# A change to a kernel

A Trainium2 kernel in Tile for eight cores. Each change is traced through the code before it is run; then its result is given, and at the end why.

## The inputs

From the reference program:

~~~python
D_MODEL = 2048
BATCH = 1
SEQ = 128
DEPTH = 1
DEC_BATCH = 1
DEC_SEQ = 256
PAST_LEN = 128
GRID_W = 64
D_MIX = D_MODEL
D_A = D_MIX // 2
D_B = D_MIX - D_A
HEAD_A = 64
H_A = D_A // HEAD_A
CHUNK = 128
H_B = 8
HEAD_B = D_B // H_B
LORA_W = 64
LORA_A = 64
N_SHIFT = 4 * D_A + 2 * LORA_W + 2 * LORA_A
P_IN = N_SHIFT + 2 * D_B
PK_HEADS = 8
D_KEY = 256
HALF_KEY = D_KEY // 2
N_KEYS = 128
N_EXPERTS = N_KEYS * N_KEYS
TOPK = 16
TOKEN_BLOCK = 128
EPS = 1e-6
GN_EPS = 64e-5
kernel_name = "hybrid_rwkv7_chunkgmlp_peer_diffusion_step"
F32 = jnp.float32
_drawn_inputs = setup_float32
def setup_float32(seed: int = 0) -> dict:
    key = jax.random.key(0)
    ks = jax.random.split(key, 40)
    nrm = lambda i, shape, s: jax.random.normal(ks[i], shape, F32) * s
    D = D_MODEL
    return {
        'x_prompt': nrm(0, (BATCH, SEQ, D), 1.0),
        'x_sample': nrm(1, (DEC_BATCH, DEC_SEQ, D), 1.0),
        'c': nrm(2, (DEC_BATCH, D), 1.0),
        'state_fwd': nrm(3, (DEC_BATCH, DEPTH, H_A, HEAD_A, HEAD_A), 0.5),
        'state_bwd': nrm(4, (DEC_BATCH, DEPTH, H_A, HEAD_A, HEAD_A), 0.5),
        'c_ctx': nrm(5, (D,), 1.0),
        'w_ada': nrm(6, (DEPTH, D, 6 * D), 0.5 * D ** -0.5),
        'b_ada': nrm(7, (DEPTH, 6 * D), 0.02),
        'g_pre1': 1.0 + nrm(8, (DEPTH, D), 0.02),
        'g_post1': 1.0 + nrm(9, (DEPTH, D), 0.02),
        'g_pre2': 1.0 + nrm(10, (DEPTH, D), 0.02),
        'g_post2': 1.0 + nrm(11, (DEPTH, D), 0.02),
        'w_in': nrm(12, (DEPTH, D, P_IN), D ** -0.5),
        'mu_shift': jax.random.uniform(ks[13], (DEPTH, N_SHIFT), F32),
        'w0': nrm(14, (DEPTH, 2, D_A), 0.5),
        'w2': nrm(15, (DEPTH, 2, LORA_W, D_A), 0.1),
        'a0': nrm(16, (DEPTH, 2, D_A), 0.3),
        'a2': nrm(17, (DEPTH, 2, LORA_A, D_A), 0.5 * LORA_A ** -0.5),
        'k_k': 0.85 + nrm(18, (DEPTH, D_A), 0.05),
        'k_a': 1.0 + nrm(19, (DEPTH, D_A), 0.05),
        'r_k': nrm(20, (DEPTH, H_A, HEAD_A), 0.1),
        'ln_x_w': 1.0 + nrm(21, (DEPTH, D_A), 0.02),
        'ln_x_b': nrm(22, (DEPTH, D_A), 0.02),
        'ln_v_w': 1.0 + nrm(23, (DEPTH, D_B), 0.02),
        'ln_v_b': nrm(24, (DEPTH, D_B), 0.02),
        'w_s': nrm(25, (DEPTH, H_B, CHUNK, CHUNK), CHUNK ** -0.5),
        'b_s': 1.0 + nrm(26, (DEPTH, H_B, CHUNK), 0.02),
        'w_out': nrm(27, (DEPTH, D_MIX, D), D_MIX ** -0.5),
        'w_query': nrm(28, (DEPTH, D, PK_HEADS * D_KEY), D ** -0.5),
        'sub_keys': nrm(29, (DEPTH, 2, PK_HEADS, N_KEYS, HALF_KEY), HALF_KEY ** -0.5),
        'expert_u': nrm(30, (DEPTH, N_EXPERTS, D), D ** -0.5),
        'expert_v': nrm(31, (DEPTH, N_EXPERTS, D), D ** -0.5),
    }
def setup_float32(seed=0):
    import zlib
    import numpy as np
    out = dict(_drawn_inputs(seed))
    spreads = {}
    factors = {'state_fwd': 4.32,
     'state_bwd': 3.625,
     'g_post2': 8.0,
     'ln_x_w': 3.137,
     'ln_x_b': 3.403,
     'ln_v_w': 3.161,
     'ln_v_b': 3.412,
     'b_s': 3.206}
    for name, (base, spread) in spreads.items():
        noise = np.random.default_rng([zlib.crc32(name.encode()), seed]).standard_normal(out[name].shape)
        drawn = base * np.exp(spread * noise) if base else spread * noise
        out[name] = jnp.asarray(drawn.astype(out[name].dtype))
    for name, factor in factors.items():
        out[name] = (out[name] * factor).astype(out[name].dtype)
    return out
def setup_inputs():
    return {k: jnp.asarray(v).astype(jnp.bfloat16) for k, v in setup_float32(0).items()}
~~~

## The kernel

This version passes the check below. Parts that the changes do not touch are left out, as marked.

~~~python
import math
from contextlib import ExitStack
from concourse import mybir
import concourse.bass as bass
from concourse.masks import make_identity
from concourse.kernels.custom_comms.mesh import (
    tile_mesh_allgather_device,
    tile_mesh_alltoall_device,
    tile_mesh_reducescatter_device,
)
BF = mybir.dt.bfloat16
F16 = mybir.dt.float16
F32 = mybir.dt.float32
FR = mybir.dt.float32r
U32 = mybir.dt.uint32
ACT = mybir.ActivationFunctionType
OP = mybir.AluOpType
AX = mybir.AxisListType
RG = [list(range(8))]
X8 = ("core_a", "core_b", "hbm")
C0 = math.exp(-0.5)
DBG = None
N1, N2 = 3, 13
GM = True
# ... lines 25 to 40 left out
def kernel(tc, ins, outs):
# ... lines 42 to 45 left out
        def __init__(self, e):
            self.e = e
        def __getattr__(self, name):
            f = getattr(self.e, name)
            def call(*a, **k):
                i = f(*a, **k)
                tail[self.e] = i
                if pinned[0]:
                    tc.keep_in_program_order(i)
                return i
            return call
    V, S, G, PE, D = Pinned(nc.vector), Pinned(nc.scalar), Pinned(nc.gpsimd), Pinned(nc.tensor), nc.sync
    pid = nc.sync.partition_id()
    pv = nc.vector.partition_id()
    def dump(name, ap):
        if DBG is not None:
            DBG(name, ap)
    def pin(i):
        return i
    def mm(out, lhsT, rhs, start=True, stop=True):
        return pin(PE.matmul(out, lhsT=lhsT, rhs=rhs, start=start, stop=stop))
    def act(out, in_, func, **k):
        return pin(S.activation(out, in_, func, **k))
    def tt(e, out, a, b, op):
        return pin(e.tensor_tensor(out, a, b, op=op))
    hist = []
    SYNC = mybir.DependencyInfo(mybir.DependencyClass.Sync, mybir.DependencyReason.DATA)
    def load(out, in_, depth=2):
        i = D.dma_start(out=out, in_=in_)
        if len(hist) >= depth:
            tc.add_manual_dep(i.ins, hist[-depth], SYNC)
        hist.append(i.ins.name)
        return i
    with tc.sbuf_pool(name="per", bufs=1) as P:
        I16 = P.tile([128, 128], F16, name="I16")
        IB = P.tile([128, 128], BF, name="IB")
        I32 = P.tile([128, 128], F32, name="I32")
# ... lines 83 to 85 left out
        onesB = P.tile([128, 128], BF, name="onesB")
        V.memset(onesB[:], 1.0)
        epsc = P.tile([128, 4], F32, name="epsc")
# ... lines 89 to 91 left out
        prm = P.tile([128, 40], F32, name="prm")
        xoT = P.tile([128, 16, 48], F32, name="xoT")
        am2 = P.tile([128, 8, 16], F32, name="am2")
        wq = P.tile([128, 16, 256], BF, name="wq")
        skT = P.tile([128, 2, 128], F32, name="skT")
        ysend = P.tile([128, 2, 8, 48], F16, name="ysend")
        yrecv = P.tile([128, 2, 8, 48], F16, name="yrecv")
        x1 = P.tile([128, 16, 48], F32, name="x1")
        h2h = P.tile([128, 16, 48], F16, name="h2h")
        h2l = P.tile([128, 16, 48], F16, name="h2l")
        sall = P.tile([128, 8, 128], BF, name="sall")
        p2 = tc.sbuf_pool(name="p2", bufs=1)
        Q = p2.__enter__()
        stT = Q.tile([128, 2, 64], F32, name="stT")
        wsT = Q.tile([128, 128], BF, name="wsT")
        bias2 = Q.tile([128, 128], F32, name="bias2")
        w2s = Q.tile([128, 128], BF, name="w2s")
        a2s = Q.tile([128, 128], BF, name="a2s")
        EP = Q.tile([128, 2, 3, 129], F32, name="EP")
        EN = Q.tile([128, 2, 3, 129], F32, name="EN")
        AR = Q.tile([128, 2, 3, 2, 128], FR, name="AR")
        BK = Q.tile([128, 2, 3, 2, 128], FR, name="BK")
        BT = Q.tile([128, 2, 3, 2, 128], F16, name="BT")
        Vt = Q.tile([128, 3, 128], F16, name="Vt")
        sg = Q.tile([128, 384], F32, name="sg")
        bn = Q.tile([128, 384], F32, name="bn")
        sbds = {}
        for d in range(2):
            for st_ in range(2):
                sbds[d, st_] = Q.tile([128, 128], FR, name=f"sbd{d}{st_}")
                G.memset(sbds[d, st_][:].bitcast(F32), 0.0)
        MK = Q.tile([128, 2, 512], F16, name="MK")
# ... lines 124 to 128 left out
        bo32 = Q.tile([128, 128], F32, name="bo32")
# ... lines 130 to 132 left out
        bor = Q.tile([128, 128], FR, name="bor")
        V.tensor_copy(bor[:], bo32[:])
        bo2 = Q.tile([128, 2], FR, name="bo2")
        V.tensor_copy(bo2[:], bo32[:, 0:128:64])
        onesr = Q.tile([128, 2], FR, name="onesr")
        V.tensor_copy(onesr[:], epsc[:, 1:2].to_broadcast([128, 2]))
        RP1 = tc.sbuf_pool(name="ring1", bufs=1, side="right")
        RR1 = RP1.__enter__()
        nring = [0]
        def ring():
            n = nring[0]
            nring[0] += 1
            if n < 12 or (n - 12) % 21 >= 15:
                return RR1.tile([128, 2048], BF, name="w4a", bufs=6)
            if (n - 12) % 21 < 4:
                return RR2.tile([128, 2048], BF, name="w4b", bufs=4)
            return RR.tile([128, 2048], BF, name="w4", bufs=11)
        wpp = tc.sbuf_pool(name="wp", bufs=1, side="right")
        WP = wpp.__enter__()
        pa2 = tc.sbuf_pool(name="pa2", bufs=1)
        A2 = pa2.__enter__()
        psap = tc.psum_pool(name="psa", bufs=1)
        psa = psap.__enter__()
        zps = A2.tile([128, 4, 6, 66], F32, name="zps")
        zpp = A2.tile([128, 4, 130], F32, name="zpp")
        lps = A2.tile([128, 2, 6, 66], F32, name="lps")
        lpp = A2.tile([128, 2, 130], F32, name="lpp")
        Pt = A2.tile([128, 2, 388], F32, name="Pt")
        rowsA = A2.tile([32, 128], BF, name="rowsA")
        rows = A2.tile([32, 128], BF, name="rows")
        for x in (rowsA, rows, zps, zpp, lps, lpp, Pt):
            G.memset(x[:], 0.0)
        a1p = tc.sbuf_pool(name="pa1", bufs=1)
        A = a1p.__enter__()
        D2 = nc.scalar
        pa_ = nc.scalar.partition_id()
        xt = A.tile([128, 3, 2048], BF, name="xt")
        xhT = A.tile([128, 16, 384], F32, name="xhT")
        hT = A2.tile([128, 16, 384], F16, name="hT")
        wl = A.tile([128, 16, 256], BF, name="wl")
        wz = [ring() for _ in range(6)]
        for t in range(2):
            load(xt[:, t, :], ins["x_sample"][0, t * 128 : (t + 1) * 128, :])
        load(xt[:, 2, :], ins["x_prompt"][0, :, :])
        cc = A.tile([32, 128], BF, name="cc")
        D2.dma_start(out=cc[0:16, :], in_=ins["c"][0, :].rearrange("(k p) -> k p", p=128))
        D2.dma_start(out=cc[16:32, :], in_=ins["c_ctx"][:].rearrange("(k p) -> k p", p=128))
        wad = []
        def load_wada(g):
            wad.append(WP.tile([128, 16, 2, 256], BF, name="wad", bufs=1))
            for kk in range(2):
                for m in range(2):
                    col = (2 * g + m) * 2048
                    load(wad[g][:, kk * 8 : kk * 8 + 8, m, :], ins["w_ada"][0, kk * 1024 : (kk + 1) * 1024, col : col + 2048]
                        .rearrange("(k p) c -> p k c", p=128)[:, :, bass.ds(pid * 256, 256)],
                    )
# ... lines 189 to 192 left out
        for kk in range(2):
            load(wl[:, kk * 8 : kk * 8 + 8, :], ins["w_in"][0, kk * 1024 : (kk + 1) * 1024, 4096:4352].rearrange("(k p) c -> p k c", p=128))
        load(w2s[:], ins["w2"][0, :, :, :].rearrange("d r c -> (d r) c"))
        load(a2s[:], ins["a2"][0, :, :, :].rearrange("d r c -> (d r) c"))
        ZO = [1, 0, 2, 5, 4, 3]
        ZC = [0, 1024, 2048, 3072, 4352, 5376]
# ... lines 199 to 211 left out
        wsr = A2.tile([128, 128], BF, name="wsr")
        bsr = A2.tile([1, 128], BF, name="bsr")
        str_ = A2.tile([128, 2, 64], BF, name="str_")
        skr = A2.tile([128, 2, 128], BF, name="skr")
        for i in ZO:
            if i == 4:
                load(wsr[:], ins["w_s"][0, 0, :, :])
                load(bsr[:], ins["b_s"][0, :, :])
                load(str_[:, 0, :], ins["state_fwd"][0, 0, :, :, :].rearrange("h v k -> (h v) k"))
                load(str_[:, 1, :], ins["state_bwd"][0, 0, :, :, :].rearrange("h v k -> (h v) k"))
                load(skr[:], ins["sub_keys"][0, :, 0, :, :].rearrange("a k c -> k a c"))
            for kk in range(2):
                for r0, n, src in smalls[:3]:
                    D.dma_start(out=rows[r0 : r0 + n, :], in_=src)
                smalls = smalls[3:]
                load(wz[ZO.index(i)][:, kk * 1024 : kk * 1024 + 1024].rearrange("p (k c) -> p k c", c=128), ins["w_in"][0, kk * 1024 : (kk + 1) * 1024, ZC[i] : ZC[i] + 1024].rearrange("(k p) c -> p k c", p=128)[:, :, bass.ds(pid * 128, 128)],
                )
        tpk = dict(name="tp", tag="tp", bufs=1)
        c32 = A.tile([32, 128], F32, name="c32")
        th = A.tile([32, 128], F32, name="th")
        act(th[:], cc[:], ACT.Tanh, scale=0.5)
        V.scalar_tensor_tensor(c32[:], th[:], 1.0, cc[:], op0=OP.add, op1=OP.mult)
        chl = A.tile([32, 2, 128], F16, name="chl")
# ... lines 235 to 237 left out
        pt = psa.tile([128, 1024], F16, **tpk)
        for h in range(2):
            PE.transpose(pt[:, h * 32 : h * 32 + 32], chl[:, h, :], I16[0:32, 0:32])
        csT = A2.tile([128, 64], F16, name="csT")
        V.tensor_copy(csT[:], pt[:, 0:64])
        prmA = A2.tile([128, 16], F32, name="prmA")
        pt = psa.tile([128, 1024], BF, **tpk)
        PE.transpose(pt[:, 0:32], rowsA[:], IB[0:32, 0:32])
        V.tensor_copy(prmA[:, 0:14], pt[:, 0:14])
        modmm = [None]
        def modvec(g):
            pm = psa.tile([128, 512], F32, name="pm", tag="pm")
            for m in range(2):
                for j in range(2):
                    for k in range(16):
                        modmm[0] = mm(pm[:, (m * 2 + j) * 4 : (m * 2 + j) * 4 + 4], wad[g][:, k, m, j * 128 : (j + 1) * 128], csT[:, k::16], start=(k == 0), stop=(k == 15))
            ms = A2.tile([128, 4, 4], F32, name="ms", bufs=2)
            V.tensor_copy(ms[:], pm[:, 0:16].rearrange("p (a b) -> p a b", a=4))
            mo = A2.tile([128, 4, 2], F32, name="mo", bufs=3)
            tt(V, mo[:], ms[:, :, 0:2], ms[:, :, 2:4], OP.add)
            bap = prmA[:, 0:12].rearrange("p (j m) -> p m j", j=2)[:, 2 * g : 2 * g + 2, :]
            tt(V, mo[:].rearrange("p (m j) v -> p m j v", m=2), mo[:].rearrange("p (m j) v -> p m j v", m=2), bap.unsqueeze(3).to_broadcast([128, 2, 2, 2]), OP.add)
            return mo
        mo0 = modvec(0)
        m1 = A.tile([128, 8], F32, name="m1")
# ... lines 263 to 266 left out
        am1 = A2.tile([128, 8, 8], F32, name="am1")
        tile_mesh_allgather_device(tc, am1[:], m1[:], "R p f -> S p R f", replica_groups=RG)
        load_wada(1)
        wo = []
        def load_wo(c):
            w = ring()
            c_ = (c + 8) % 16
            load(w[:], ins["w_out"][0, c_ * 128 : (c_ + 1) * 128, :])
            wo.append((c_, w))
        ssx = A.tile([128, 3], F32, name="ssx")
        rsx = A.tile([128, 3], F32, name="rsx")
        rhi = A.tile([128, 3], F16, name="rhi")
        rh32 = A.tile([128, 3], F32, name="rh32")
        rlo = A.tile([128, 3], F32, name="rlo")
        dg = A.tile([128, 3, 2, 128], F16, name="dg")
        for t in range(3):
            c1 = slice(t, t + 1)
            sqj = A.tile([128, 2048], BF, name="sqj", bufs=2)
            if t == 1:
                V.tensor_tensor_reduce(sqj[:], xt[:, t, :], xt[:, t, :], 1.0, 0.0, OP.mult, OP.add, ssx[:, c1])
            else:
                act(sqj[:], xt[:, t, :], ACT.Square, accum_out=ssx[:, c1])
            V.tensor_scalar(ssx[:, c1], ssx[:, c1], 1.0 / 2048, 1e-6, op0=OP.mult, op1=OP.add)
            tt(G, rsx[:, c1], ssx[:, c1], epsc[:, 2:3], OP.pow)
# ... lines 291 to 295 left out
        with tc.psum_pool(name="psx", bufs=2) as psx:
            for t in range(3):
              with tc.issue_after(modmm[0].ins) if t else ExitStack():
                for kq in range(4):
                    px = psx.tile([128, 512], F32, name="px", bufs=4)
# ... lines 301 to 307 left out
                    else:
                        act(dst, px[:].rearrange("p (k c) -> p k c", k=4), ACT.Copy)
        HE = "VAVAGVAVVAVAGVAVVAVAGVAVVAVAVVAV"
        for k in range(16):
# ... lines 312 to 317 left out
                    (V if e == "V" else G).tensor_scalar(hT[:, k, c0:c1], xhT[:, k, c0:c1], gs, sh, op0=OP.mult, op1=OP.add)
                else:
                    act(hT[:, k, c0:c1], xhT[:, k, c0:c1], ACT.Identity, scale=gs, bias=sh)
        hO = A.tile([128, 16, 48], F16, name="hO")
# ... lines 322 to 324 left out
        def params():
            pt = psa.tile([128, 1024], BF, **tpk)
            PE.transpose(pt[:, 0:32], rows[:], IB[0:32, 0:32])
            V.tensor_copy(prm[:, 0:24], pt[:, 0:24])
            V.tensor_scalar(mu[:, :, 0], prm[:, 0:6], -1.0, 1.0, op0=OP.mult, op1=OP.add)
            V.tensor_scalar(mu[:, :, 1], prm[:, 0:6], 0.25, None, op0=OP.mult)
            V.tensor_scalar(mu[:, :, 2], prm[:, 0:6], 0.5, None, op0=OP.mult)
            V.tensor_scalar(hb[:], prm[:, 6:10], 0.5, None, op0=OP.mult)
            V.tensor_scalar(ka[:, 0:1], prm[:, 11:12], 0.5, None, op0=OP.mult)
            V.tensor_scalar(ka[:, 1:2], prm[:, 11:12], -0.5, 1.0, op0=OP.mult, op1=OP.add)
        mu = A2.tile([128, 6, 3], F32, name="mu")
        hb = A2.tile([128, 4], F32, name="hb")
        ka = A2.tile([128, 2], F32, name="ka")
        lzm = A2.tile([128, 2, 48], F32, name="lzm")
        def zmm(pz, i, k0=0, k1=16):
            for k in range(k0, k1):
                mm(pz[:, 0:384], wz[ZO.index(i)][:, k * 128 : (k + 1) * 128], hT[:, k, :], start=(k == 0), stop=(k == 15))
        def evac(pz, i):
            t1 = A.tile([128, 384], F32, name="t1", bufs=2)
            act(zps[:, i, 1:5, 1:65], pz[:, 0:256].rearrange("p (a b) -> p a b", a=4), ACT.Copy)
            act(zpp[:, i, 1:129], pz[:, 256:384], ACT.Copy)
            act(t1[:], pz[:, 0:384], ACT.Copy, scale=mu[:, i, 0:1])
            return t1
        def shift(e, zs, zp, o4, op_):
            tt(e, o4, zs[:, 1:5, 0:64], zs[:, 1:5, 2:66], OP.add)
            tt(e, op_, zp[:, 0:128], zp[:, 2:130], OP.add)
            tt(e, o4, o4, zs[:, 0:4, 1:65], OP.add)
            tt(e, o4, o4, zs[:, 2:6, 1:65], OP.add)
        def mix(e, out, t1, zs, zp, i):
            sh4 = A.tile([128, 4, 64], F32, name="sh4", bufs=2)
            shp = A.tile([128, 128], F32, name="shp", bufs=2)
            shift(e, zs, zp, sh4[:], shp[:])
            if e is G:
                sm = A.tile([128, 384], F32, name="sm")
                G.tensor_scalar(sm[:, 0:256], sh4[:].rearrange("p a b -> p (a b)"), mu[:, i, 1:2], None, op0=OP.mult)
                G.tensor_scalar(sm[:, 256:384], shp[:], mu[:, i, 2:3], None, op0=OP.mult)
                tt(G, out[:], sm[:], t1[:], OP.add)
                return
            e.scalar_tensor_tensor(out[:, 256:384], shp[:], mu[:, i, 2:3], t1[:, 256:384], op0=OP.mult, op1=OP.add)
            e.scalar_tensor_tensor(out[:, 0:256], sh4[:].rearrange("p a b -> p (a b)"), mu[:, i, 1:2], t1[:, 0:256], op0=OP.mult, op1=OP.add)
        pszp = tc.psum_pool(name="psz", bufs=1)
        psz = pszp.__enter__()
        bank = lambda n, dt=F32: psz.tile([128, 512 if dt == F32 else 1024], dt, name=n)
        pzt = lambda: psz.tile([128, 512], F32, name="pz", bufs=3)
# ... lines 369 to 372 left out
        pl = psa.tile([128, 512], F32, name="pm", tag="pm")
# ... lines 374 to 378 left out
        A = B0 = b0p.__enter__()
        za = A.tile([128, 4, 384], F32, name="za")
        ug = A.tile([128, 384], F32, name="ug")
        gv = A.tile([128, 384], F32, name="gv")
        tha = A.tile([128, 2, 384], F32, name="tha")
        lz = A.tile([128, 8, 2, 48], F32, name="lz")
        zl = A.tile([128, 384], F32, name="zl")
        lt = A.tile([128, 2, 384], F32, name="lt")
        tl = A.tile([128, 384], F16, name="tl")
        la = A.tile([128, 384], F16, name="la")
        t1k = evac(zk, 1)
        act(lzm[:], pl[:, 0:96].rearrange("p (a f) -> p a f", a=2), ACT.Copy)
        tile_mesh_allgather_device(tc, lz[:].rearrange("p r a f -> p r (a f)"), lzm[:].rearrange("p a f -> p (a f)"), "R p f -> S p R f", replica_groups=RG)
        mix(V, za[:, 1, :], t1k, zps[:, 1], zpp[:, 1], 1)
        kk = B0.tile([128, 384], F32, name="kk")
        ksq = B0.tile([128, 384], FR, name="ksq")
        kn = B0.tile([128, 6], F32, name="kn")
        kr = B0.tile([128, 6], F32, name="kr")
        kb = B0.tile([128, 3, 2, 64], F32, name="kb")
        kkh = B0.tile([128, 384], F32, name="kkh")
        kka = B0.tile([128, 2, 384], F32, name="kka")
        kd = B0.tile([128, 2, 384], F32, name="kd")
        V.tensor_scalar(kk[:], za[:, 1, :], prm[:, 10:11], None, op0=OP.mult)
        act(ksq[:], kk[:], ACT.Square)
        zr = pzt()
        zmm(zr, 0, 0, 10)
        pk = bank("pst")
        for n in range(3):
            mm(pk[:, 2 * n : 2 * n + 2], ksq[:, n * 128 : (n + 1) * 128], bo2[:])
        zmm(zr, 0, 10, 16)
        V.tensor_scalar(kn[:], pk[:, 0:6], 1e-24, None, op0=OP.max)
        tt(G, kr[:], kn[:], epsc[:, 2:3].to_broadcast([128, 6]), OP.pow)
        t1r = evac(zr, 0)
        mix(V, za[:, 0, :], t1r, zps[:, 0], zpp[:, 0], 0)
        zv = pzt()
        zmm(zv, 2)
        V.tensor_copy(kb[:], kr[:].rearrange("p (n h) -> p n h", n=3).unsqueeze(3).to_broadcast([128, 3, 2, 64]))
        pkk = bank("psp")
        for n in range(3):
            PE.transpose(pkk[:, n * 128 : (n + 1) * 128], kb[:, n].rearrange("p h c -> p (h c)"), I32[:])
        tt(V, kk[:], kk[:], pkk[:, 0:384], OP.mult)
        for a in range(2):
            act(lps[:, a, 1:5, 1:65].rearrange("p r (q f) -> p r q f", q=2), lz[:, :, a, 0:32].rearrange("p (r q) f -> p r q f", q=2), ACT.Copy)
            act(lpp[:, a, 1:129].rearrange("p (r f) -> p r f", f=16), lz[:, :, a, 32:48], ACT.Copy)
            act(lt[:, a, 0:256].rearrange("p (r c) -> p r c", c=64), lps[:, a, 1:5, 1:65], ACT.Copy, scale=mu[:, 4 + a, 0:1])
            act(lt[:, a, 256:384], lpp[:, a, 1:129], ACT.Copy, scale=mu[:, 4 + a, 0:1])
        mix(V, zl, lt[:, 0, :], lps[:, 0], lpp[:, 0], 4)
        mix(G, la, lt[:, 1, :], lps[:, 1], lpp[:, 1], 5)
        act(tl[:], zl[:], ACT.Tanh)
        zg_ = pzt()
        zmm(zg_, 5, 0, 4)
        thw = A.tile([128, 2, 384], F32, name="thw")
        Pc = A.tile([128, 2, 3, 129], F32, name="Pc")
        pw = [bank("pst"), bank("pvt")]
        for d in range(2):
            s = slice(d * 64, d * 64 + 64)
            mm(pw[d][:, 0:384], w2s[s, :], tl[s, :])
            act(thw[:, d, :], pw[d][:, 0:384], ACT.Tanh, scale=0.5, bias=hb[:, d : d + 1])
        zmm(zg_, 5, 4, 16)
        G.tensor_scalar(kkh[:], kk[:], 0.5, None, op0=OP.mult)
        t1v = evac(zv, 2)
        pt = psa.tile([128, 1024], BF, **tpk)
        for d in range(2):
            for h in range(2):
                s = slice(h * 64, h * 64 + 64)
                PE.transpose(pt[s, d * 64 : d * 64 + 64], str_[s, d, :], IB[s, s])
        act(stT[:], pt[:, 0:128].rearrange("p (a b) -> p a b", a=2), ACT.Copy)
        pt = psa.tile([128, 1024], BF, **tpk)
        PE.transpose(pt[:, 0:128], wsr[:], IB[:])
        for h in range(2):
            PE.transpose(pt[:, 128 + h * 128 : 256 + h * 128], skr[:, h, :], IB[:])
        act(wsT[:], pt[:, 0:128], ACT.Copy)
        act(skT[:], pt[:, 128:384].rearrange("p (a b) -> p a b", a=2), ACT.Copy)
# ... lines 452 to 455 left out
        for d in range(2):
            s = slice(d * 64, d * 64 + 64)
            pw = bank("pst" if d == 0 else "psp")
            mm(pw[:, 0:384], a2s[s, :], la[s, :])
            act(tha[:, d, :], pw[:, 0:384], ACT.Tanh, scale=0.5, bias=hb[:, 2 + d : 3 + d])
# ... lines 461 to 463 left out
        act(gv[:], zg_[:, 0:384], ACT.Gelu_apprx_tanh)
        gvr = B0.tile([128, 384], FR, name="gvr", tag="ksq")
        gsr = B0.tile([128, 384], FR, name="gsr", tag="zl")
        act(gvr[:], gv[:], ACT.Copy)
        act(gsr[:], gv[:], ACT.Square)
        zu_ = pzt()
        zmm(zu_, 4)
        pb = psa.tile([128, 512], F32, name="pm", tag="pm")
        mm(pb[:, 0:128], onesB[:], wsT[:])
        mm(pb[:, 128:256], onesB[0:1, :], bsr[:])
        bst = A.tile([128, 128], F32, name="bst")
        act(bst[:], pb[:, 128:256], ACT.Copy)
        V.scalar_tensor_tensor(bias2[:], pb[:, 0:128], prm[:, 16:17], bst[:], op0=OP.mult, op1=OP.add)
# ... lines 477 to 483 left out
        for d in range(2):
# ... lines 485 to 489 left out
            V.scalar_tensor_tensor(AR[:, d, :, 0, :], c3(kk[:]), -1.0, Ea, op0=OP.mult, op1=OP.mult)
            tt(G, AR[:, d, :, 1, :], c3(za[:, 0, :]), Er, OP.mult)
            tt(V, BK[:, d, :, 0, :], c3(kka[:, d, :]), Eb, OP.mult)
            tt(V, kd[:, d, :], kd[:, d, :], za[:, 1, :], OP.mult)
            tt(V, BK[:, d, :, 1, :], c3(kd[:, d, :]), Eb, OP.mult)
        for d in range(2):
            if d == 1:
                pst = psa.tile([128, 512], F32, name="pm", tag="pm")
                for t in range(3):
                    mm(pst[:, t * 2 : t * 2 + 2], gvr[:, t * 128 : (t + 1) * 128], onesr[:])
                    mm(pst[:, 6 + t * 2 : 8 + t * 2], gsr[:, t * 128 : (t + 1) * 128], onesr[:])
                stm = B0.tile([128, 12], F32, name="stm")
                V.tensor_copy(stm[:], pst[:, 0:12])
                mo1 = modvec(1)
                load_wada(2)
            for n in range(3):
                for h in range(2):
                    s = slice(h * 64, h * 64 + 64)
                    pg = bank(("pst", "pvt", "psp")[gi % 3])
                    gi += 1
                    mm(pg[:, 0:256], BK[s, d, n, 0, :], AR[s, d, n].rearrange("p q c -> p (q c)"))
                    mm(pg[:, 256:512], BK[s, d, n, 1, :], AR[s, d, n].rearrange("p q c -> p (q c)"))
                    g = Q.tile([128, 512], F16, name=f"G{d}{n}{h}")
                    if h == 0 or n == 2:
                        tt(V, g[:], pg[:], MK[:, d, :], OP.mult)
                    else:
                        gt = B0.tile([128, 512], F32, name="gt", tag=("Pc", "lz")[gi % 2])
                        act(gt[:], pg[:], ACT.Copy)
                        tt(G, g[:], gt[:], MK[:, d, :], OP.mult)
                    Gm[d, n, h] = g
        act(ug[:], zu_[:, 0:384], ACT.Gelu_apprx_tanh)
        t1g = evac(zq_, 3)
        sta = B0.tile([128, 8, 12], F32, name="sta")
        tile_mesh_allgather_device(tc, sta[:], stm[:], "R p f -> S p R f", replica_groups=RG)
# ... lines 524 to 527 left out
        mix(V, za[:, 2, :], t1v, zps[:, 2], zpp[:, 2], 2)
        Pm = {}
        if True:
            units = [(d, n) for n in range(3) for d in range(2)]
            L = {}
            for d, n in units:
                pA = bank("pvt", F16)
                for h in range(2):
                    for b in range(2):
                        q = slice(b * 64, b * 64 + 64)
                        PE.transpose(pA[q, h * 64 : h * 64 + 64], Gm[d, n, h][q, q], I16[q, q])
                l0 = Q.tile([128, 2, 192], F16, name=f"L{d}{n}", bufs=2)
                V.tensor_copy(l0[:, :, 128:192], pA[:, 0:128].rearrange("p (h c) -> p h c", h=2))
                L[d, n] = l0
            ei = 0
            for i in range(6):
                if i == 3:
                    pinned[0] = True
                    st = B0.tile([128, 12], F32, name="st")
                    V.tensor_reduce(st[:], sta[:].rearrange("p r f -> p f r"), axis=AX.X, op=OP.add)
                    vmu = B0.tile([128, 3], F32, name="vmu")
                    vrs = B0.tile([128, 3], F32, name="vrs")
# ... lines 550 to 553 left out
                    vr2 = B0.tile([128, 3], F32, name="vr2")
                    tt(G, vr2[:], vrs[:], epsc[:, 2:3].to_broadcast([128, 3]), OP.pow)
                    pgt = psz.tile([128, 512], F32, name="pst")
                    for t in range(3):
                        PE.transpose(pgt[:, t * 128 : (t + 1) * 128], gv[:, t * 128 : (t + 1) * 128], I32[:])
                    vh = B0.tile([128, 3, 128], F16, name="vh")
                    for t in range(3):
                        V.tensor_scalar(vh[:, t, :], pgt[:, t * 128 : (t + 1) * 128], vmu[:, t : t + 1], vr2[:, t : t + 1], op0=OP.subtract, op1=OP.mult)
                    psp = psz.tile([128, 512], F32, name="psp")
                    for t in range(3):
                        mm(psp[:, t * 128 : (t + 1) * 128], vh[:, t, :], wsT[:])
                    yg = B0.tile([128, 384], F32, name="yg", tag="kkh")
                    V.scalar_tensor_tensor(yg[:].rearrange("p (t c) -> p t c", t=3), psp[:, 0:384].rearrange("p (t c) -> p t c", t=3), prm[:, 15:16], bias2[:].unsqueeze(1).to_broadcast([128, 3, 128]), op0=OP.mult, op1=OP.add)
                    def put(e, y, g, j):
                        for c0, c1, f0, f1 in ((0, 256, 0, 32), (256, 384, 32, 48)):
                            tt(e, ysend[:, j, :, f0:f1], y[:, c0:c1].rearrange("p (r f) -> p r f", r=8), g[:, c0:c1].rearrange("p (r f) -> p r f", r=8), OP.mult)
                    put(G, yg, ug, 1)
                    dump("yg", yg[:])
                    tile_mesh_alltoall_device(tc, yrecv[:, 1], ysend[:, 1], replica_groups=RG)
                    pinned[0] = False
                if i == 4:
                    BH = B0.tile([128, 2, 3, 2, 128], F16, name="BH", tag="thw")
                    v16 = B0.tile([128, 384], F16, name="v16", tag="tl")
                    act(v16[:], za[:, 2, :], ACT.Copy)
                    pvt = bank("pvt", F16)
                    for n in range(3):
                        PE.transpose(pvt[:, n * 128 : (n + 1) * 128], v16[:, n * 128 : (n + 1) * 128], I16[:])
                    act(Vt[:], pvt[:, 0:384].rearrange("p (n c) -> p n c", n=3), ACT.Copy)
                    for d in range(2):
                        for n in range(3):
                            es = EP[:, 0, n, 128:129] if d == 0 else EN[:, 1, n, 0:1]
                            act(BH[:, d, n], BK[:, d, n].bitcast(F32), ACT.Copy, scale=es)
                    for d in range(2):
                        pvt = psz.tile([128, 1024], F16, name="pvt")
                        for n in range(3):
                            for q in range(2):
                                PE.transpose(pvt[:, (n * 2 + q) * 128 : (n * 2 + q + 1) * 128], BH[:, d, n, q, :], I16[:])
                        act(BT[:, d], pvt[:, 0:768].rearrange("p (n q c) -> p n q c", n=3, q=2), ACT.Copy)
                for d, n in units:
                    l0 = L[d, n]
                    pl_ = pzt()
                    for h in range(2):
                        o = h * 192
                        for b in range(2):
                            q = slice(b * 64, b * 64 + 64)
                            Bm = Gm[d, n, h][q, q] if i == 0 else l0[q, h, 0:64]
                            Am = l0[q, h, 128:192]
# ... lines 601 to 613 left out
                    if i < 5:
                        l1 = Q.tile([128, 2, 192], F16, name=f"L{d}{n}", bufs=2)
                        dst, src = l1[:].rearrange("p h c -> p (h c)"), pl_[:, 0:384]
                        L[d, n] = l1
                    else:
                        l1 = Q.tile([128, 2, 64], F16, name=f"P{d}{n}")
# ... lines 620 to 623 left out
                    else:
                        act(dst, src, ACT.Copy)
                    ei += 1
        with tc.issue_after(dlast.ins):
            mo2 = modvec(2)
        mix(G if GM else V, za[:, 3, :], t1g, zps[:, 3], zpp[:, 3], 3)
        act(sg[:], za[:, 3, :], ACT.Tanh, scale=0.5)
        G.tensor_scalar(sg[:], sg[:], 0.5, 0.5, op0=OP.mult, op1=OP.add)
        bnr = B0.tile([128, 384], FR, name="bnr", tag="kb")
        tt(G, bn[:], kd[:, 0, :], kd[:, 1, :], OP.add)
        V.scalar_tensor_tensor(bnr[:], bn[:], prm[:, 12:13], za[:, 0, :], op0=OP.mult, op1=OP.mult)
        pbn = psz.tile([128, 512], F32, name="psp")
        mm(pbn[:, 0:384], bor[:], bnr[:])
        tt(V, bn[:], pbn[:, 0:384], za[:, 2, :], OP.mult)
        m2 = A2.tile([128, 16], F32, name="m2")
        m2v = m2[:].rearrange("p (q j v) -> p q j v", q=4, j=2)
        for j in range(2):
            V.tensor_scalar(m2v[:, 0, j, :], mo1[:, j, :], prm[:, 17 + j : 18 + j], None, op0=OP.mult)
            V.tensor_scalar(m2v[:, 2, j, :], mo2[:, j, :], 1.0, prm[:, 19 + j : 20 + j], op0=OP.add, op1=OP.mult)
            V.tensor_scalar(m2v[:, 3, j, :], mo2[:, 2 + j, :], prm[:, 21 + j : 22 + j], None, op0=OP.mult)
        V.tensor_copy(m2v[:, 1, :, :], mo1[:, 2:4, :])
        tile_mesh_allgather_device(tc, am2[:], m2[:], "R p f -> S p R f", replica_groups=RG)
        xo_ = A.tile([128, 2048], BF, name="xo")
        xo = xo_[0:48, :]
        load(xo[0:32, :], ins["x_sample"][0, bass.ds(pid * 32, 32), :])
        load(xo[32:48, :], ins["x_prompt"][0, bass.ds(pid * 16, 16), :])
        pt = psa.tile([128, 1024], BF, **tpk)
        for k in range(16):
            PE.transpose(pt[:, k * 48 : k * 48 + 48], xo[:, k * 128 : (k + 1) * 128], IB[0:48, 0:48])
        act(xoT[:], pt[:, 0:768].rearrange("p (k f) -> p k f", k=16), ACT.Copy)
        late.close()
        pszp.__exit__(None, None, None)
# ... lines 656 to 659 left out
        VC = ((0, 32), (32, 48))
        def modop(e, out, in0, q, op, r0=0, r1=8, c=VC, o0=0):
            for v, (c0, c1) in enumerate(c):
                if c1 <= c0:
                    continue
                m = am2[:, r0:r1, q * 4 : q * 4 + 4].rearrange("p r (j v) -> p r j v", j=2)[:, :, :, v]
                e.tensor_tensor(
                    out[:, :, c0 - o0 : c1 - o0].rearrange("p (r j) f -> p r j f", j=2),
                    in0[:, :, c0 - o0 : c1 - o0].rearrange("p (r j) f -> p r j f", j=2),
                    m.unsqueeze(3).to_broadcast([128, r1 - r0, 2, c1 - c0]), op=op)
        RP2 = tc.sbuf_pool(name="ring2", bufs=1, side="right")
        RR2 = RP2.__enter__()
        RP = tc.sbuf_pool(name="ring", bufs=1, side="right")
        RR = RP.__enter__()
        for c in range(6, 16):
            load_wo(c)
        load(wq[:], ins["w_query"][0, :, :].rearrange("(k p) c -> p k c", p=128))
        with tc.sbuf_pool(name="pb", bufs=1) as B:
            pso = tc.psum_pool(name="pso", bufs=1)
            po = pso.__enter__()
            pO = [po.tile([128, 8, 48], F32, name=f"pO{i}", tag=f"pO{i}") for i in range(2)]
            def oproj(cs):
                for hf in range(2):
                    for dd in range(8):
                        dt = hf * 8 + dd
                        for c in cs:
                            c_, w = wo[c]
                            last = mm(pO[hf][:, dd, :], w[:, dt * 128 : (dt + 1) * 128], yrecv[:, c_ // 8, c_ % 8, :], start=(c == 0 and dd == 0), stop=(c == 15 and dd == 7))
                return last
            eTs = []
            ers = []
            def eload():
                eT = ring()
                er = RR.tile([128, 2048], BF, name="er", bufs=4)
                load(er[:], ins["expert_u"][0, len(eTs) * 128 : (len(eTs) + 1) * 128, :])
                eTs.append(eT)
                ers.append(er)
            def xpose(pe2, tag="pe2"):
# ... lines 698 to 700 left out
                for g in range(2):
                    if g == 1:
                        pe = pe2.tile([128, 1024], BF, name="pe2", tag=tag)
                    else:
                        pe = po.tile([128, 1024], BF, name="pe")
# ... lines 706 to 711 left out
            with tc.psum_pool(name="psc", bufs=1) as ps:
                pY = ps.tile([128, 512], F32, name="pY")
                ny = [0]
                def ymm(*a):
                    i = mm(*a, start=ny[0] == 0, stop=ny[0] == 31)
                    ny[0] += 1
                    return i
                fin = B.tile([128, 2, 64], BF, name="fin")
                Snew = {}
                mids = None
                for step in (0, 2, 1):
                    for d in range(2):
# ... lines 724 to 734 left out
                        pX = ps.tile([128, 512], F32, name=f"pX{d}{pp}")
# ... lines 736 to 740 left out
                        X = B.tile([128, 128], F16, name=f"X{d}{pp}")
# ... lines 742 to 744 left out
                        U = B.tile([128, 128], F16, name=f"U{d}{pp}")
# ... lines 746 to 753 left out
                        Z = B.tile([128, 128], F16, name=f"Z{d}{pp}")
# ... lines 755 to 760 left out
                        if step != 1:
                            mm(pX[:, 384:512], BT[:, d, n, 0, :], U[:], stop=False)
                            mm(pX[:, 384:512], BT[:, d, n, 1, :], Vt[:, n, :], start=False)
                            sn = B.tile([128, 64], F32, name=f"sn{d}{step}")
# ... lines 765 to 781 left out
                y = B.tile([128, 6, 64], F32, name="y")
                ysq = B.tile([128, 6, 64], F32, name="ysq")
                yp = pY[:, 0:384].rearrange("p (a b) -> p a b", a=6)
                ym = B.tile([128, 6], F32, name="ym")
                yv = B.tile([128, 6], F32, name="yv")
                yr = B.tile([128, 6], F32, name="yr")
# ... lines 788 to 796 left out
                pT = ps.tile([128, 512], F32, name="pX00")
                for n in range(3):
                    PE.transpose(pT[:, n * 128 : (n + 1) * 128], y[:, 2 * n : 2 * n + 2, :].rearrange("p a b -> p (a b)"), I32[:])
                ya = B.tile([128, 384], F32, name="ya")
# ... lines 801 to 805 left out
                pF = ps.tile([128, 512], F32, name="pX01")
# ... lines 807 to 823 left out
        def rms_rstd(sq, pool, psp_, nm, n=48):
            pq = psp_.tile([128, 64], F32, name="pq_" + nm)
            for k in range(16):
                mm(pq[:, 0:n], onesB[:], sq[:, k, :], start=(k == 0), stop=(k == 15))
            r = pool.tile([128, n], F32, name="r_" + nm)
            act(r[:], pq[:, 0:n], ACT.Sqrt, scale=1.0 / 2048, bias=epsc[:, 0:1])
            pin(V.reciprocal(r[:], r[:]))
            return r[:].unsqueeze(1).to_broadcast([128, 16, n])
        with tc.sbuf_pool(name="po", bufs=1) as B, tc.psum_pool(name="psr", bufs=1) as ps:
            o = B.tile([128, 16, 48], F32, name="o")
            sq = B.tile([128, 16, 48], BF, name="sq")
# ... lines 835 to 838 left out
            KS = 11
# ... lines 840 to 842 left out
            sq1 = B.tile([128, 16, 48], BF, name="sq1")
            act(sq1[:, 0:KS], x1[:, 0:KS], ACT.Square)
            act(sq1[:, KS:16], x1[:, KS:16], ACT.Square)
            xg = B.tile([128, 16, 48], F32, name="xg")
# ... lines 847 to 860 left out
        with tc.sbuf_pool(name="pe", bufs=1) as E:
            hh = E.tile([128, 8, 16, 48], F16, name="hh")
            hl = E.tile([128, 8, 16, 48], F16, name="hl", tag="hl")
# ... lines 864 to 871 left out
            GA = E.tile([128, 16, 8, 48], F16, name="GA")
            with tc.sbuf_pool(name="pt", bufs=1) as T, tc.psum_pool(name="pse", bufs=1) as ps:
                payl = T.tile([128, 3, 3, 16], F32, name="payl")
                io16 = T.tile([128, 16], F32, name="io16")
                G.iota(io16[:], [[1, 16]], base=0, channel_multiplier=0, allow_small_or_imprecise_dtypes=True)
                io12 = T.tile([128, 128, 16], F16, name="io12")
                G.iota(io12[:], [[1, 128], [0, 16]], base=0, channel_multiplier=0, allow_small_or_imprecise_dtypes=True)
                q32 = T.tile([128, 2, 384], F32, name="q32")
                pq = [po.tile([128, 512], F32, name=f"pq{hf}", tag=f"pO{hf}") for hf in range(2)]
# ... lines 881 to 891 left out
                def top16(vals, idx, src):
                    V.max(vals[:, 0:8], src)
                    V.max_index(idx[:, 0:8], vals[:, 0:8], src)
                    V.match_replace(src, vals[:, 0:8], src, -3.0e38)
                    V.max(vals[:, 8:16], src)
                    V.max_index(idx[:, 8:16], vals[:, 8:16], src)
                tsv = T.tile([128, 3, 16], F32, name="tsv")
                ss = T.tile([128, 3, 2, 128], F32, name="ss")
                ex = T.tile([128, 3, 16], F32, name="ex")
                sm = T.tile([128, 3], F32, name="sm")
                nm = T.tile([128, 3], F32, name="nm")
                for t in range(3):
                    pss = ps.tile([128, 512], F32, name="pss", bufs=2)
# ... lines 905 to 907 left out
                    vals = T.tile([128, 2, 16], F32, name="vals", bufs=2)
                    idx = T.tile([128, 2, 16], U32, name="idx", bufs=2)
                    idf = T.tile([128, 2, 16], F32, name="idf", bufs=2)
# ... lines 911 to 913 left out
                    cand = T.tile([128, 16, 16], F32, name="cand", bufs=2)
                    tt(V, cand[:], vals[:, 0].unsqueeze(2).to_broadcast([128, 16, 16]), vals[:, 1].unsqueeze(1).to_broadcast([128, 16, 16]), OP.add)
                    pos = T.tile([128, 16], U32, name="pos", bufs=2)
                    top16(tsv[:, t], pos[:], cand[:].rearrange("p a b -> p (a b)"))
                    ab = T.tile([128, 2, 16], U32, name="ab", bufs=2)
                    abf = T.tile([128, 2, 16], F32, name="abf", bufs=2)
# ... lines 920 to 924 left out
                    for hf in range(2):
                        eq = T.tile([128, 16, 16], F32, name="eq", bufs=3)
# ... lines 927 to 932 left out
                slt = T.tile([16, 8, 3, 48], F32, name="slt")
                for v in range(3):
                    pp = ps.tile([16, 512], F32, name="pss", bufs=2)
# ... lines 936 to 941 left out
                sl = T.tile([128, 3, 48], F32, name="sl")
                tile_mesh_alltoall_device(tc, sl[:].rearrange("p v f -> p (v f)"), slt[:].rearrange("p s v f -> p s (v f)"), "R k S x -> S (R k) x", replica_groups=RG)
                s16 = T.tile([128, 3, 48], F16, name="s16")
                V.tensor_copy(s16[:], sl[:])
                Cr = E.tile([128, 3, 8, 16, 16], F16, name="Cr", tag="hl")
                for g in range(3):
                    Cs = T.tile([128, 8, 16, 16], F16, name="Cs", bufs=2)
                    oa = T.tile([128, 128, 16], F16, name="oa", bufs=2)
                    ob = T.tile([128, 128, 16], F16, name="ob", bufs=2)
# ... lines 951 to 954 left out
                    for f4 in range(0, 16, 4):
                        pc = ps.tile([128, 512], F32, name="pss", bufs=2)
# ... lines 957 to 964 left out
                for i in range(16):
                    eT = eTs[i]
                    pu = ps.tile([128, 512], F32, name="pu", bufs=2)
# ... lines 968 to 979 left out
            with tc.sbuf_pool(name="pf", bufs=1) as T, tc.psum_pool(name="psf", bufs=1) as ps:
                pinned[0] = True
                def vgemm(g, mid=None):
                    f0 = g * 16
                    oT = T.tile([128, 16, 16], F32, name="oT", bufs=2)
                    sq = T.tile([128, 16, 16], BF, name="sqf", bufs=2)
                    orcs = []
                    for q in range(2):
                        os_ = T.tile([128, 8, 8, 16], BF, name="os_", bufs=4)
                        orc = T.tile([128, 8, 16], BF, name="orc", bufs=4)
                        for dp in range(2):
                            if q == 1 and mid is not None:
                                (vtail_a if dp == 0 else vtail_b)(*mid)
                            po_ = ps.tile([128, 4, 128], F32, name="po", bufs=3)
# ... lines 994 to 1006 left out
                def vtail_a(g, oT, sq, orcs):
                    for q in range(2):
                        act(sq[:, q * 8 : q * 8 + 8], orcs[q][:], ACT.Square)
                        m = am2[:, q * 4 : q * 4 + 4, 12:16].rearrange("p r (j v) -> p r j v", j=2)[:, :, :, g // 2]
                        tt(V, oT[:, q * 8 : q * 8 + 8].rearrange("p (r j) f -> p r j f", j=2), orcs[q][:].rearrange("p (r j) f -> p r j f", j=2), m.unsqueeze(3).to_broadcast([128, 4, 2, 16]), OP.mult)
                fbs = {}
                def vtail_b(g, oT, sq, orcs):
                    f0 = g * 16
                    rf = rms_rstd(sq, T, ps, "f", 16)
                    fb = fbs[g] = T.tile([128, 16, 16], BF, name="fb", bufs=2)
                    tt(V, oT[:], oT[:], rf, OP.mult)
                    tt(V, fb[:], oT[:], x1[:, :, f0 : f0 + 16], OP.add)
                def vtail_c(g, oT, sq, orcs):
                    f0 = g * 16
                    fb = fbs[g]
                    fo = T.tile([16, 2048], BF, name="fo", bufs=2)
                    for q in range(2):
                        pf = ps.tile([16, 1024], BF, name="pf", bufs=2)
# ... lines 1025 to 1030 left out
                    fa = T.tile([128, 2048], BF, name="fa", bufs=2)
# ... lines 1032 to 1047 left out
~~~

## The check

Each version is built for the chip and then run in the instruction-level simulator with its race detector on. The run must end, and the outputs must be finite and agree with the reference within bounds. A version can fail by a data race, a semaphore race, a deadlock, NaN or inf, wrong values, a read of memory that it has not written, or a refusal by the build. The simulator fills memory that was never written with NaN and refuses most reads of bytes that still belong to an earlier tile. Tile gives a tile its slot at its first write; tiles of one tag take their slots in the order in which the code first writes them, while other ready work may be reordered; a deadlock over slots is found when the kernel is built.

## Change 1, to the kernel above

~~~diff
--- before.py
+++ after.py
@@ -209,23 +209,22 @@
             (21, 2, ins["g_post2"][0, :].rearrange("(a c) -> a c", a=2)),
         ]
         smalls = list(ld)
-        wsr = A2.tile([128, 128], BF, name="wsr")
-        bsr = A2.tile([1, 128], BF, name="bsr")
-        str_ = A2.tile([128, 2, 64], BF, name="str_")
-        skr = A2.tile([128, 2, 128], BF, name="skr")
         for i in ZO:
-            if i == 4:
-                load(wsr[:], ins["w_s"][0, 0, :, :])
-                load(bsr[:], ins["b_s"][0, :, :])
-                load(str_[:, 0, :], ins["state_fwd"][0, 0, :, :, :].rearrange("h v k -> (h v) k"))
-                load(str_[:, 1, :], ins["state_bwd"][0, 0, :, :, :].rearrange("h v k -> (h v) k"))
-                load(skr[:], ins["sub_keys"][0, :, 0, :, :].rearrange("a k c -> k a c"))
             for kk in range(2):
                 for r0, n, src in smalls[:3]:
                     D.dma_start(out=rows[r0 : r0 + n, :], in_=src)
                 smalls = smalls[3:]
                 load(wz[ZO.index(i)][:, kk * 1024 : kk * 1024 + 1024].rearrange("p (k c) -> p k c", c=128), ins["w_in"][0, kk * 1024 : (kk + 1) * 1024, ZC[i] : ZC[i] + 1024].rearrange("(k p) c -> p k c", p=128)[:, :, bass.ds(pid * 128, 128)],
                 )
+        wsr = A2.tile([128, 128], BF, name="wsr")
+        load(wsr[:], ins["w_s"][0, 0, :, :])
+        bsr = A2.tile([1, 128], BF, name="bsr")
+        load(bsr[:], ins["b_s"][0, :, :])
+        str_ = A2.tile([128, 2, 64], BF, name="str_")
+        load(str_[:, 0, :], ins["state_fwd"][0, 0, :, :, :].rearrange("h v k -> (h v) k"))
+        load(str_[:, 1, :], ins["state_bwd"][0, 0, :, :, :].rearrange("h v k -> (h v) k"))
+        skr = A2.tile([128, 2, 128], BF, name="skr")
+        load(skr[:], ins["sub_keys"][0, :, 0, :, :].rearrange("a k c -> k a c"))
         tpk = dict(name="tp", tag="tp", bufs=1)
         c32 = A.tile([32, 128], F32, name="c32")
         th = A.tile([32, 128], F32, name="th")
@@ -437,18 +436,6 @@
         zmm(zg_, 5, 4, 16)
         G.tensor_scalar(kkh[:], kk[:], 0.5, None, op0=OP.mult)
         t1v = evac(zv, 2)
-        pt = psa.tile([128, 1024], BF, **tpk)
-        for d in range(2):
-            for h in range(2):
-                s = slice(h * 64, h * 64 + 64)
-                PE.transpose(pt[s, d * 64 : d * 64 + 64], str_[s, d, :], IB[s, s])
-        act(stT[:], pt[:, 0:128].rearrange("p (a b) -> p a b", a=2), ACT.Copy)
-        pt = psa.tile([128, 1024], BF, **tpk)
-        PE.transpose(pt[:, 0:128], wsr[:], IB[:])
-        for h in range(2):
-            PE.transpose(pt[:, 128 + h * 128 : 256 + h * 128], skr[:, h, :], IB[:])
-        act(wsT[:], pt[:, 0:128], ACT.Copy)
-        act(skT[:], pt[:, 128:384].rearrange("p (a b) -> p a b", a=2), ACT.Copy)
         for d in range(2):
             V.tensor_tensor_scan(Pt[:, d, 1:385], thw[:, d, :], epsc[:, 1:2].to_broadcast([128, 384]), 0.0, op0=OP.add, op1=OP.add)
             for n in range(3):
@@ -461,19 +448,8 @@
             act(EP[:, d], Pc[:, d], ACT.Exp, scale=-C0 / 2)
             act(EN[:, d], Pc[:, d], ACT.Exp, scale=C0 / 2)
             act(kd[:, d, :], tha[:, d, :], ACT.Identity, scale=ka[:, 0:1], bias=ka[:, 1:2])
-        act(gv[:], zg_[:, 0:384], ACT.Gelu_apprx_tanh)
-        gvr = B0.tile([128, 384], FR, name="gvr", tag="ksq")
-        gsr = B0.tile([128, 384], FR, name="gsr", tag="zl")
-        act(gvr[:], gv[:], ACT.Copy)
-        act(gsr[:], gv[:], ACT.Square)
         zu_ = pzt()
         zmm(zu_, 4)
-        pb = psa.tile([128, 512], F32, name="pm", tag="pm")
-        mm(pb[:, 0:128], onesB[:], wsT[:])
-        mm(pb[:, 128:256], onesB[0:1, :], bsr[:])
-        bst = A.tile([128, 128], F32, name="bst")
-        act(bst[:], pb[:, 128:256], ACT.Copy)
-        V.scalar_tensor_tensor(bias2[:], pb[:, 0:128], prm[:, 16:17], bst[:], op0=OP.mult, op1=OP.add)
         zq_ = pzt()
         zmm(zq_, 3)
         for c in range(6):
@@ -494,12 +470,6 @@
             tt(V, BK[:, d, :, 1, :], c3(kd[:, d, :]), Eb, OP.mult)
         for d in range(2):
             if d == 1:
-                pst = psa.tile([128, 512], F32, name="pm", tag="pm")
-                for t in range(3):
-                    mm(pst[:, t * 2 : t * 2 + 2], gvr[:, t * 128 : (t + 1) * 128], onesr[:])
-                    mm(pst[:, 6 + t * 2 : 8 + t * 2], gsr[:, t * 128 : (t + 1) * 128], onesr[:])
-                stm = B0.tile([128, 12], F32, name="stm")
-                V.tensor_copy(stm[:], pst[:, 0:12])
                 mo1 = modvec(1)
                 load_wada(2)
             for n in range(3):
@@ -517,15 +487,17 @@
                         act(gt[:], pg[:], ACT.Copy)
                         tt(G, g[:], gt[:], MK[:, d, :], OP.mult)
                     Gm[d, n, h] = g
+        act(gv[:], zg_[:, 0:384], ACT.Gelu_apprx_tanh)
         act(ug[:], zu_[:, 0:384], ACT.Gelu_apprx_tanh)
         t1g = evac(zq_, 3)
-        sta = B0.tile([128, 8, 12], F32, name="sta")
-        tile_mesh_allgather_device(tc, sta[:], stm[:], "R p f -> S p R f", replica_groups=RG)
+        gvr = B0.tile([128, 384], FR, name="gvr", tag="ksq")
+        gsr = B0.tile([128, 384], FR, name="gsr", tag="zl")
+        act(gvr[:], gv[:], ACT.Copy)
+        act(gsr[:], gv[:], ACT.Square)
         pinned[0] = False
         late = ExitStack()
         for i in list(tail.values()):
             late.enter_context(tc.issue_after(i.ins))
-        mix(V, za[:, 2, :], t1v, zps[:, 2], zpp[:, 2], 2)
         Pm = {}
         if True:
             units = [(d, n) for n in range(3) for d in range(2)]
@@ -541,6 +513,36 @@
                 L[d, n] = l0
             ei = 0
             for i in range(6):
+                if i == 1:
+                    pst = psa.tile([128, 512], F32, name="pm", tag="pm")
+                    for t in range(3):
+                        mm(pst[:, t * 2 : t * 2 + 2], gvr[:, t * 128 : (t + 1) * 128], onesr[:])
+                        mm(pst[:, 6 + t * 2 : 8 + t * 2], gsr[:, t * 128 : (t + 1) * 128], onesr[:])
+                    stm = B0.tile([128, 12], F32, name="stm")
+                    V.tensor_copy(stm[:], pst[:, 0:12])
+                    sta = B0.tile([128, 8, 12], F32, name="sta")
+                    tile_mesh_allgather_device(tc, sta[:], stm[:], "R p f -> S p R f", replica_groups=RG)
+                if i == 1:
+                    pt = psa.tile([128, 1024], BF, **tpk)
+                    for d in range(2):
+                        for h in range(2):
+                            s = slice(h * 64, h * 64 + 64)
+                            PE.transpose(pt[s, d * 64 : d * 64 + 64], str_[s, d, :], IB[s, s])
+                    V.tensor_copy(stT[:], pt[:, 0:128].rearrange("p (a b) -> p a b", a=2))
+                    pt = psa.tile([128, 1024], BF, **tpk)
+                    PE.transpose(pt[:, 0:128], wsr[:], IB[:])
+                    for h in range(2):
+                        PE.transpose(pt[:, 128 + h * 128 : 256 + h * 128], skr[:, h, :], IB[:])
+                    V.tensor_copy(wsT[:], pt[:, 0:128])
+                    act(skT[:], pt[:, 128:384].rearrange("p (a b) -> p a b", a=2), ACT.Copy)
+                    pb = psa.tile([128, 512], F32, name="pm", tag="pm")
+                    mm(pb[:, 0:128], onesB[:], wsT[:])
+                    mm(pb[:, 128:256], onesB[0:1, :], bsr[:])
+                    bst = A.tile([128, 128], F32, name="bst")
+                    V.tensor_copy(bst[:], pb[:, 128:256])
+                    V.scalar_tensor_tensor(bias2[:], pb[:, 0:128], prm[:, 16:17], bst[:], op0=OP.mult, op1=OP.add)
+                if i == 2:
+                    mix(V, za[:, 2, :], t1v, zps[:, 2], zpp[:, 2], 2)
                 if i == 3:
                     pinned[0] = True
                     st = B0.tile([128, 12], F32, name="st")
~~~

### Trace

1. Hunks, in order.
   - Loads hunk: `wsr`, `bsr`, `str_`, `skr` (pool A2, one tag each) are loaded after all six `wz` tiles, not inside the loop at `i == 4`.
   - After `t1v = evac(zv, 2)`: two `tp` tiles with the transposes and copies to `stT`, `wsT`, `skT` leave.
   - Before `zu_`: `gv`, `gvr` (tag `ksq`), `gsr` (tag `zl`) leave; after `zmm(zu_, 4)`, `pb` (tag `pm`), `bst`, `bias2` leave.
   - In the `d == 1` arm: `pst` (tag `pm`) and `stm` leave.
   - After the Gm loop: `gv`, `gvr`, `gsr` enter; the `sta` gather and `mix` of `za[:, 2]` leave.
   - In the six-trip loop: at `i == 1`, `pst`, `stm`, gather, `stT`, `wsT`, `skT`, `bias2`; at `i == 2`, the `mix`. Copies to `stT`, `wsT`, `bst` move from S to V.

2. Loads. Does a later place in the `load` chain close a cycle? Each load waits for the load two before it. The six `wz` tiles are `ring()` calls n = 0..5, all `w4a` with `bufs=6`, so none waits for a slot. The four moved tiles have private tags. The next slot-limited load is `load_wada(1)`, whose `wad` has `bufs=1` and waits for `modvec(0)`, which reads `wad[0]`, `csT`, `prmA` and none of the moved tiles. No cycle. The `rows` trips are untouched: six tiles by two `kk`, at most three smalls each. The first reads of the moved tiles are the transposes and the `bsr` matmul at `i == 1`, which follow by data dependency.

3. PSUM tag `pz`, `bufs=3`. Question: does `gv` reading `zg_` later starve a slot? The printed calls run `zr`, `zv`, `zg_`, `zu_`, `zq_`; the definition of `zk` is partly left out. `zv` is read by `t1v = evac(zv, 2)` before `zq_` is written, and `zr` earlier still. `zg_`, `zu_`, `zq_` can therefore hold all three slots through the Gm loop, which of pool `psz` uses only `pst`, `pvt`, `psp`. The next `pz` tile is `pl_` at `i == 0`. By then, in program order, stand `act(gv[:], zg_[:, 0:384], ...)`, `act(ug[:], zu_...)` and `evac(zq_, 3)`, none of which needs a `pl_`. The slots come free.

4. SBUF tags `ksq` and `zl`. `gvr` takes the slot of `ksq`, last read by the three `pk` matmuls. `gsr` takes that of `zl`, last read by `act(tl[:], zl[:], ACT.Tanh)`. Both reads are earlier, and no other printed tile takes either tag. `gt` takes `Pc`, so it does not collide.
   The new readers of `gvr` and `gsr` are the `pst` matmuls at `i == 1`, after both activations. `gv` itself is read again only by the `pgt` transposes at `i == 3`.

5. PSUM tag `pm`, `bufs=1`. The new order is `modvec(0)`, `pl`, `modvec(1)`, `pst`, `pb`, `modvec(2)`. Each tile must be drained without needing a later one.
   - `modvec(1)` is drained by the `ms` copy.
   - `pst` needs `gvr`, `gsr`, `onesr` and is drained by `V.tensor_copy(stm[:], pst[:, 0:12])`.
   - `pb` needs `wsT`, `onesB`, `bsr`; it is drained by `bst` and by the `bias2` instruction.
   - `modvec(2)` stands after the loop.
   `pst` does not need the gather it feeds, so the slot turns without a cycle. The `pst` matmuls are each single start/stop groups on disjoint columns. The Trainium skill's PSUM page says `first_mm` clears bits and leaves data, so finished columns survive the next group's start.

6. PSUM tag `tp`, `bufs=1`. Earlier is the `params` tile; then the state tile, the `wsr`/`skr` tile, and last the `xo` tile. The state tile is drained by the V copy to `stT`. The second is drained by V (`wsT`) and S (`skT`), two engines on one bank. Could those reads collide? The Trainium skill's PSUM page makes even two readers of a bank a collision, and Tile's bank tracker serializes any pair of engines on one bank within a tensor. It closes there, as it does for the four transposes writing halves of partitions, all on TensorE.
   New operands on V: PSUM bf16 source at column 0 into fp32 `stT` and bf16 `wsT`, and fp32 `pb[:, 128:256]` into `bst`. Reads from PSUM may be any dtype at element alignment, and the destinations are SBUF. `bias2` has only one PSUM tensor input, `pb`; `bst` is SBUF and `prm` is a pointer scalar, so the rule on two PSUM inputs is kept.

7. First reads of the moved results. `wsT` is next read by the `psp` matmuls at `i == 3`, `bias2` by `yg` at `i == 3`, and `sta` by `V.tensor_reduce(st[:], ...)` at `i == 3`. All are written at `i == 1`. `stT` has no printed reader before the loop; the scan that starts from the state is partly left out and stands after it. `skT` belongs to the key scores, also later. The left-out ranges between the old and new places hold setup lines, several of them visible as diff context, with no use of these names there.

8. `mix` at `i == 2`. Does `t1v` survive? `t1` has `bufs=2`: `t1k` slot 0, `t1r` slot 1, `t1v` slot 0, `t1g` slot 1. `t1r` is finished by its own mix before `t1g`. No fifth `t1` is written, and slot 0 keeps `t1v` until its last read, the mix at `i == 2`. `zps[:, 2]` is not rewritten. `sh4` and `shp` with two slots are drained inside each mix. The readers of `za[:, 2]` are `act(v16[:], za[:, 2, :], ...)` at `i == 4` and the `bn` product after the loop. Both follow.

9. Collective and pinning. At `i == 1` `pinned[0]` is False and the `late` edges hold new work behind the pinned tails; those tails were issued earlier in code, so the edges point backwards. The gather order remains `am1`, `lz`, `sta`, then the `yrecv[:, 1]` exchange, then `am2`, equally on all cores. The pinned block at `i == 3` starts with `st`, which needs the gather, which needs only `stm` and peers' `stm`. None of those needs anything from the `i == 3` block. The `late` edges touch the collective too, but its ready signals are exempt. No hang follows.

10. Values. V copies replace S copies with the same scale and dtypes; `gv`, `gvr`, `gsr` use the same functions on the same inputs. No tile grows and no tag is added, so no space sum is due.

11. Weighing: every moved write precedes its readers under the same name, and each single-slot tag drains without a later tile. The riskiest new access is the late read of `zg_`, with all three `pz` slots occupied until `act(gv[:], zg_[:, 0:384], ...)`; that line precedes the first `pl_` and closes it. The residual doubt lies in the left-out definition of `dlast` and in the unpinned ordering. The forecast is a pass.

Verdict before the run: it passes the check (chance of passing: 88 in 100).

### Result

The version passed the check.

## Why change 1 passed

A near version deadlocked:

~~~text
concourse.bass_interp.DeadlockException: Deadlock detected!
Tile pm_918 (needed by I-919, InstMatmult from kernel.py::51) is waiting for a slot of tag 'pm' (without tag= or offset=, a tile's tag is its name) of pool 'psa' (bufs=1); all of that tag's slots are held by pm_838.
Tile wad_998 (needed by I-999, InstDMACopy from kernel.py::74) is waiting for a slot of tag 'wad' (without tag= or offset=, a tile's tag is its name) of pool 'wp' (bufs=1); all of that tag's slots are held by wad_364.
If the tiles on a line above must be live at the same time, raise bufs= for their tag or give some of them another tag.
[cut]
~~~

From that version to this one (the hunks that bear on the fault; 5 others are left out):

~~~diff
--- before.py
+++ after.py
@@ -462,16 +449,6 @@
             act(EN[:, d], Pc[:, d], ACT.Exp, scale=C0 / 2)
             act(kd[:, d, :], tha[:, d, :], ACT.Identity, scale=ka[:, 0:1], bias=ka[:, 1:2])
-        act(gv[:], zg_[:, 0:384], ACT.Gelu_apprx_tanh)
-        gvr = B0.tile([128, 384], FR, name="gvr", tag="ksq")
-        gsr = B0.tile([128, 384], FR, name="gsr", tag="zl")
-        act(gvr[:], gv[:], ACT.Copy)
-        act(gsr[:], gv[:], ACT.Square)
         zu_ = pzt()
         zmm(zu_, 4)
-        pb = psa.tile([128, 512], F32, name="pm", tag="pm")
-        mm(pb[:, 0:128], onesB[:], wsT[:])
-        mm(pb[:, 128:256], onesB[0:1, :], bsr[:])
-        bst = A.tile([128, 128], F32, name="bst")
-        act(bst[:], pb[:, 128:256], ACT.Copy)
         zq_ = pzt()
         zmm(zq_, 3)
@@ -494,12 +471,5 @@
         for d in range(2):
             if d == 1:
-                pst = psa.tile([128, 512], F32, name="pm", tag="pm")
-                for t in range(3):
-                    mm(pst[:, t * 2 : t * 2 + 2], gvr[:, t * 128 : (t + 1) * 128], onesr[:])
-                    mm(pst[:, 6 + t * 2 : 8 + t * 2], gsr[:, t * 128 : (t + 1) * 128], onesr[:])
-                stm = B0.tile([128, 12], F32, name="stm")
-                V.tensor_copy(stm[:], pst[:, 0:12])
                 mo1 = modvec(1)
-                V.scalar_tensor_tensor(bias2[:], pb[:, 0:128], prm[:, 16:17], bst[:], op0=OP.mult, op1=OP.add)
                 load_wada(2)
             for n in range(3):
@@ -541,4 +514,34 @@
             ei = 0
             for i in range(6):
+                if i == 1:
+                    pst = psa.tile([128, 512], F32, name="pm", tag="pm")
+                    for t in range(3):
+                        mm(pst[:, t * 2 : t * 2 + 2], gvr[:, t * 128 : (t + 1) * 128], onesr[:])
+                        mm(pst[:, 6 + t * 2 : 8 + t * 2], gsr[:, t * 128 : (t + 1) * 128], onesr[:])
+                    stm = B0.tile([128, 12], F32, name="stm")
+                    V.tensor_copy(stm[:], pst[:, 0:12])
+                    sta = B0.tile([128, 8, 12], F32, name="sta")
+                    tile_mesh_allgather_device(tc, sta[:], stm[:], "R p f -> S p R f", replica_groups=RG)
+                if i == 1:
+                    pt = psa.tile([128, 1024], BF, **tpk)
+                    for d in range(2):
+                        for h in range(2):
+                            s = slice(h * 64, h * 64 + 64)
+                            PE.transpose(pt[s, d * 64 : d * 64 + 64], str_[s, d, :], IB[s, s])
+                    V.tensor_copy(stT[:], pt[:, 0:128].rearrange("p (a b) -> p a b", a=2))
+                    pt = psa.tile([128, 1024], BF, **tpk)
+                    PE.transpose(pt[:, 0:128], wsr[:], IB[:])
+                    for h in range(2):
+                        PE.transpose(pt[:, 128 + h * 128 : 256 + h * 128], skr[:, h, :], IB[:])
+                    V.tensor_copy(wsT[:], pt[:, 0:128])
+                    act(skT[:], pt[:, 128:384].rearrange("p (a b) -> p a b", a=2), ACT.Copy)
+                    pb = psa.tile([128, 512], F32, name="pm", tag="pm")
+                    mm(pb[:, 0:128], onesB[:], wsT[:])
+                    mm(pb[:, 128:256], onesB[0:1, :], bsr[:])
+                    bst = A.tile([128, 128], F32, name="bst")
+                    V.tensor_copy(bst[:], pb[:, 128:256])
+                    V.scalar_tensor_tensor(bias2[:], pb[:, 0:128], prm[:, 16:17], bst[:], op0=OP.mult, op1=OP.add)
+                if i == 2:
+                    mix(V, za[:, 2, :], t1v, zps[:, 2], zpp[:, 2], 2)
                 if i == 3:
                     pinned[0] = True
~~~

The place where this could most easily have broken is tag `pm` of pool `psa`, which has one slot. The last reader of each `pm` tile must not be held behind work that needs the next `pm` tile; the surest way is to have it stand in the code before the next `pm` tile is first written.

In the passing version the second-trip block writes `pb`, copies `pb[:, 128:256]` to `bst`, and finishes with `V.scalar_tensor_tensor(bias2[:], pb[:, 0:128], ...)`. The next `pm` tile is the one in `modvec(2)`, after the loop, so the slot is free.

The near version kept `pb` before the Gm loop but put that `bias2` line after `mo1 = modvec(1)`. The message says `pm_918`, needed by a matmul, waits for the slot held by `pm_838`. `pm_838` is `pb`, the only earlier `pm` tile whose last read stands behind a later `pm` tile, and `pm_918` is the next one written after it, `pst` in the `d == 1` arm: `pst` and `modvec(1)` both stand ahead of the read that would release `pb`. The numbers fit: `pst` with its six matmuls and the `stm` tile and copy make 9, `modvec(1)` makes 70 and the `bias2` line 1, which is the 80 from `pm_918` to `wad_998`. The printed `pinned[0] = False` after the Gm loop implies that pinning was on here, so V keeps program order: the `bias2` line waits behind the `stm` copy, the copy needs `pst`, and `pst` needs the slot of `pb`.

The `wad` line follows: `load_wada(2)` needs the slot that `modvec(1)` must finish reading, and `modvec(1)` is behind the same `pm` slot.

The rule comes from the message (all slots of the tag held) together with the first-write order of tiles of one tag and, here, the pinned order on V, which keeps the releasing read from being moved ahead. The build finds it, so no program exists.

On a chip. No chip run of this version is shown, and a pass in the simulator leaves that open.

The trace in hindsight. The forecast was right. Step 5 decided it: "it is drained by `bst` and by the `bias2` instruction", before `modvec(2)`. Two false steps found. Step 7 says that `wsT` is next read by the `psp` matmuls at `i == 3`, but `mm(pb[:, 0:128], onesB[:], wsT[:])` reads it first, at `i == 1`; the write still precedes it. Step 6 lets the bank tracker cover the four `stT` transposes "all on TensorE", but Tile gives two TensorE accesses to one bank queue order only; here the two row tiles (`h = 0` and `h = 1`) write different 32-partition quadrants, and the collision between row tiles was measured within one quadrant. One more clause is unsupported. Step 7 says `stT` "has no printed reader before the loop; the scan that starts from the state is partly left out and stands after it", which holds, but its "left-out ranges between the old and new places hold setup lines ... with no use of these names there" claims more than is printed: the `Gm` setup is only partly visible in context, so that clause is a guess. Step 3 leaves `zk` undefined, and step 11 names `zg_` as riskiest, where the near run points to `pm`. The pass settles the doubts about `dlast` and the unpinned order for this build and simulator.

To carry over. When moving blocks that use a one-slot PSUM tag, list that tag's tiles in first-write order and check that each tile's last reader stands in the code before the next tile's first write.
